# A change to a kernel

A Trainium2 kernel in raw Bass. Each change is traced through the code before it is run; then its result is given, and at the end why.

## The inputs

From the reference program:

~~~python
D_MODEL = 1024
BATCH = 1
SEQ = 512
DEPTH = 2
N_META = 16
NORM_EPS = 1e-6
SSM_D_INNER = 2 * D_MODEL
SSM_HEAD_DIM = 64
SSM_HEADS = SSM_D_INNER // SSM_HEAD_DIM
SSM_GROUPS = 4
SSM_HEADS_PER_GROUP = SSM_HEADS // SSM_GROUPS
SSM_STATE = 128
SSM_CONV = 4
SSM_CHUNK = 256
SSM_CONV_DIM = SSM_D_INNER + 2 * SSM_GROUPS * SSM_STATE
SSM_IN_DIM = SSM_D_INNER + SSM_CONV_DIM + SSM_HEADS
SB_HEAD_DIM = 64
SB_HEADS = D_MODEL // SB_HEAD_DIM
SB_WIDTH = SB_HEADS * SB_HEAD_DIM
SB_Q_BLOCK = 128
D_FF = 256 * ((8 * D_MODEL // 3 + 255) // 256)
FFN_CONV = 3
HEAD_DIM = 64
FOX_HEADS = 8
RET_HEADS = 8
FOX_WIDTH = FOX_HEADS * HEAD_DIM
RET_WIDTH = RET_HEADS * HEAD_DIM
EVEN_MIX_WIDTH = FOX_WIDTH + RET_WIDTH
FOX_Q_BLOCK = 128
RET_CHUNK = 128
EVEN_SIZES = (FOX_WIDTH, FOX_WIDTH, FOX_WIDTH, FOX_HEADS, RET_WIDTH, RET_WIDTH, RET_WIDTH, EVEN_MIX_WIDTH)
EVEN_IN = sum(EVEN_SIZES)
EVEN_SPLITS = tuple(int(v) for v in np.cumsum(EVEN_SIZES)[:-1])
NSA_HEADS = 16
def setup_inputs(seed=0):
    out = dict(first_inputs(seed))
    for name, value in second_inputs(seed + 1).items():
        if name != "x":
            out[name + "_2"] = value
    return out
def setup_inputs(seed=0):
    import zlib
    import numpy as np
    out = dict(_drawn_inputs(seed))
    spreads = {}
    factors = {'kv_norm': 4.857,
     'sb_norm': 8.0,
     'ffn_norm': 2.926,
     'ffn_conv_b': 2.876,
     'even_b_f_2': 42.352,
     'even_gn_g_2': 2.894,
     'odd_norm_g_2': 3.478,
     'odd_b_gate_2': 7.019,
     'odd_pe_k_2': 8.0,
     'odd_pe_v_2': 3.523}
    for name, (base, spread) in spreads.items():
        noise = np.random.default_rng([zlib.crc32(name.encode()), seed]).standard_normal(out[name].shape)
        drawn = base * np.exp(spread * noise) if base else spread * noise
        out[name] = jnp.asarray(drawn.astype(out[name].dtype))
    for name, factor in factors.items():
        out[name] = (out[name] * factor).astype(out[name].dtype)
    return out
~~~

## The kernel

This version passes the check below. Parts that the changes do not touch are left out, as marked.

~~~python
from contextlib import ExitStack
import numpy as np
import concourse.bass as bass
from concourse import mybir
F32 = mybir.dt.float32
ACT = mybir.ActivationFunctionType
ALU = mybir.AluOpType
AX = mybir.AxisListType
P = 128
D = 1024
KD = D // P
META = 16
S = 512
L = META + S
LH = L // 2
SKIP = META - 2
L1 = L - SKIP
BANK = 512
EPS = 1e-6
GN_EPS = 1e-5
BIG = 1e30
GROUPS = 4
HPG = 8
HEADS = 32
DI = 2048
CHUNKS = [(0, META)] + [(META + P * c, P) for c in range(4)]
CONV = 4
# ... lines 28 to 30 left out
DH = 64
# ... lines 32 to 39 left out
PIECES = 4
DK = FT // 2
FIRST = 3
WEIGHT_GAIN = {"sbk": "kv_norm", "sbv": "kv_norm", "sbq": "sb_norm"}
def layout(fields):
    at, out = 0, {}
# ... lines 46 to 61 left out
PAR_A = PARAMS["kv_norm"][0]
TABLES, N_TABLES = layout([("decay", RETH * 512), ("cmp_bias", NH * 4 * CB)])
def ssd_order():
# ... lines 65 to 106 stand in the diff
for _step in SSD:
    if _step[0] not in OFF_TILE:
        SSD_M[_step] = len(SSD_M)
# ... lines 110 to 114 left out
        SSD_UNIT[_step] = SSD_UNITS.index(_first)
# ... lines 116 to 143 left out
    at, out = 0, {}
# ... lines 145 to 166 left out
def build(nc, x_in, stream, down, params_in, tables_in, out):
    ctx = ExitStack()
    with ctx:
        def sb(name, shape):
            return ctx.enter_context(nc.sbuf_tensor(name, shape, F32))
# ... lines 172 to 179 left out
        def sem(name):
            if name not in sems:
                sems[name] = ctx.enter_context(nc.semaphore(name))
            return sems[name]
        ring, ring_at = sb_at("ring", [P, R, SLOT])
        par = sb("par", [P, N_PARAMS])
        hT = sb("hT", [P, KD, L])
        uT, uT_at = sb_at("uT", [P, KD, L])
        sq = sb("sq", [P, 2, L])
# ... lines 189 to 191 left out
        HS = 2
        HRING = ARENA - HS * SLOT
        UH = HRING - KD * L
        arena, arena_at = sb_at("arena", [P, ARENA])
# ... lines 196 to 198 left out
        PC = ctx.enter_context(nc.psum_tensor("PC", [P, 2, BANK], F32))
        PD = ctx.enter_context(nc.psum_tensor("PD", [P, 2, BANK], F32))
        def prm(name, rows=P):
            at, n = PARAMS[name]
            return par[0:rows, at:at + n]
        def carve(fields):
            at, views = 0, {}
            for name, *dims in fields:
                n = int(np.prod(dims))
                v = arena[:, at:at + n]
                if len(dims) == 2:
                    v = v.rearrange("p (a b) -> p a b", a=dims[0])
                elif len(dims) == 3:
                    v = v.rearrange("p (a b c) -> p a b c", a=dims[0], b=dims[1])
                elif len(dims) == 4:
                    v = v.rearrange("p (a b c d) -> p a b c d", a=dims[0], b=dims[1], c=dims[2])
                views[name] = v
                at += n
            assert at <= ARENA, at
            return views
# ... lines 219 to 222 left out
        for first, cols in ((0, 2 * DK * L), (UH, ARENA - UH), (NORMED, 2 * KD * L)):
# ... lines 224 to 226 left out
        def r32(ap, first=None):
            for at, cols, t in rounded[ap.tensor.name]:
                if at == first or first is None and at <= ap.offset < at + cols:
                    return bass.AP(tensor=t, offset=ap.offset - at if at else ap.offset,
                                   ap=((cols, P),) + tuple(ap.ap)[1:])
        def split(ap, first=None):
            return r32(ap, first).bitcast(F32)
# ... lines 234 to 255 left out
        ident, ones = prm("ident"), prm("ones")
        V0 = BANK - LH
# ... lines 258 to 266 left out
        raw_ready = [sem(f"raw_ready{r}") for r in range(HS)]
        ps_full = sem("ps_full")
# ... lines 269 to 294 left out
        def signal(eng, *what):
            eng.drain()
            for s in what:
                eng.sem_inc(s, 1)
# ... lines 299 to 303 left out
            return PS[(M0[stage] + j) % 2]
        def free_of(stage, j):
            return ps_free[(M0[stage] + j) % 2]
# ... lines 307 to 320 stand in the diff
        sums = PC[:, :, :].rearrange("p a b -> p (a b)")[:, V0:V0 + L]
        def x_of(g):
            return ssd["Xs"][:, g % 2, :, :]
        def y_high(g):
            return ssd["Zs"] if g == GROUPS - 1 else ssd["YH"]
        def conv_n(what, g, j):
            return [x for x in SSD if x[0] in ("B", "C", "x")].index((what, g, j))
        def conv_channels(what, g, j):
# ... lines 329 to 334 stand in the diff
                     ("U", 2, 816)])
        def sb_zone(u):
            return [slice(0, 432), slice(432, 848), slice(848, 1360)][u % 3]
# ... lines 338 to 348 left out
        def mix_parts(n):
            kind, _, part = MIX[n]
            ret = kind == "ret"
            tiles = ([(0, 0)], [(1, 0), (3, 384)], [(2, 0)]) if ret else ([(3, 0)], [(2, 0), (0, 384)], [(1, 0)])
# ... lines 353 to 489 left out
        def _(pe):
# ... lines 491 to 509 left out
            def project(stage, it, per, j, r, k_n, mcol, moving, high=None, ready=None, within=None):
                tile = tile_of(stage, j)
                width = moving.shape[2]
                v0 = first_column(width)
                cut = lambda w: w[:, 0:k_n * (DK * P if k_n == DK else SLOT) // k_n].rearrange("p (k m) -> p k m", k=k_n)
                w = cut(rest_slot(H0[stage] + r) if high is not None else ring[:, slot_of(stage, r), :])
                for k in range(k_n):
                    if within and k == k_n - 1:
                        within()
                    if ready:
                        pe.wait_ge(ready[0], (ready[1][k] if isinstance(ready[1], list) else ready[1] + k) + 1)
                    for a, b in pieces(width):
                        out_, first, last_ = tile[:, v0 + a:v0 + b], k == 0, k == k_n - 1
                        if high is None:
                            last = mm(out_, w[:, k, mcol:mcol + P], moving[:, k, a:b], start=first, stop=last_)
                        else:
                            wh = cut(high_slot(H0[stage] + r))
                            last = three(out_, w[:, k, mcol:mcol + P], wh[:, k, mcol:mcol + P], moving[:, k, a:b],
                                         high[:, k, a:b], first, last_)
                return last
# ... lines 530 to 535 left out
            def project_units(stage, units, moving, high=None, ready=None, within=None):
                first = units[0] if isinstance(units, range) else 0
                for r in units if isinstance(units, range) else range(units):
                    unit_ready(stage, 0, r)
                    for m in range(2):
                        acquire(pe, stage, 0, 2 * R, 2 * r + m)
                        new = r == first and m == 0
# ... lines 543 to 549 stand in the diff
                return pick[0:96, h:h + 1].to_broadcast([96, P])
            def pe_step(what, g, j):
                M = SSD_M.get((what, g, j))
# ... lines 553 to 568 left out
                elif what in ("B", "C", "x", "z"):
                    unit = SSD_UNIT[what, g, j]
                    unit_ready("ssd", 0, unit)
                    acquire(pe, "ssd", 0, 2, M)
                    mcol = P if what == "C" else P * (j % 2)
                    first = (sem("u0_full"), 0) if (what, g) == ("B", 0) else None
                    project("ssd", 0, 1, M, unit, KD, mcol, uT, uh, first).then_inc(ps_full, 1)
# ... lines 576 to 584 stand in the diff
                        nc.tensor.transpose(t[0:n, 32 * c:32 * c + 32], ssd_dt["dt"][0:32, at:at + n], ident[0:32, 0:32])
                        last = nc.tensor.transpose(t[0:n, BANK + 32 * c:BANK + 32 * c + 32], acs_keep[0:32, at:at + n],
                                                   ident[0:32, 0:32])
# ... lines 588 to 594 left out
                elif what == "bt":
                    pe.wait_ge(sem("bc_full"), 2 * g + 2)
                    nc.tensor.transpose(t[0:META, BANK:BANK + P], Bs[:, 0:META], ident)
                    for c in range(1, 5):
                        at, n = CHUNKS[c]
# ... lines 600 to 609 stand in the diff
                    for e in range(HPG):
                        last = mm(t[:, e * META:(e + 1) * META], sel(g, e), acs_parts[0:96, 0:META], start=True, stop=True)
# ... lines 612 to 620 stand in the diff
                        at, n = CHUNKS[c]
                        for q in range(4):
                            last = nc.tensor.transpose(t[0:n, i * BANK + q * P:i * BANK + (q + 1) * P],
                                                       x_of(g)[:, q, at:at + n], ident)
                    last.then_inc(ps_full, 1)
# ... lines 626 to 666 stand in the diff
                n = ffn_width(i)
                for half, part in enumerate("ab"):
# ... lines 669 to 706 left out
            def sb_scores(u):
# ... lines 708 to 714 left out
                def hide(e, a, q0, q1):
                    return mm(sb_z(u, e)[:, a:a + q1 - q0], ident_b[:, :], hidden_b[:, q0:q1], start=False, stop=True,
                              skip_group_check=True)
# ... lines 718 to 785 left out
            project_units("wo", 4, ol[:, :, SKIP:], oh[:, :, SKIP:], (sem("oT_full"), 0))
# ... lines 787 to 1008 left out
        def _(act):
# ... lines 1010 to 1042 left out
            def high_part(stage, it, r):
# ... lines 1044 to 1049 left out
                act.wait_ge(raw_ready[h % HS], it * (R // HS) * 16 + 16 * (h // HS + 1))
                if real in WEIGHT_GAIN:
                    for k in range(KD):
                        cols = slice(256 * k, 256 * k + 256)
                        last = A(r32(high_slot(h)[:, cols]), raw_slot(h)[:, cols], ACT.Copy,
                                 scale=prm(WEIGHT_GAIN[real])[:, k:k + 1])
                    last.then_inc(sem("high_full"), 1)
                else:
                    A(r32(high_slot(h)[:, 0:width]), raw_slot(h)[:, 0:width], ACT.Copy).then_inc(sem("high_full"), 1)
# ... lines 1059 to 1071 left out
            for k in range(KD):
                if k % 2 == 0:
                    act.wait_ge(sem(f"x_in{k // 2}"), 16)
                A(r32(uh[:, k, :]), hT[:, k, :], ACT.Copy, scale=prm("ssd_norm")[:, k:k + 1]).then_inc(sem("uh0_full"), 1)
                if k >= 2:
                    act.wait_ge(sem("sum_seen"), k - 1)
                A(sq[:, k % 2, :], hT[:, k, :], ACT.Square).then_inc(sem("square_full"), 1)
            high_part("ssd", 0, 1)
            def act_step(what, g, j):
                M = SSD_M.get((what, g, j))
                t = PS[M % 2] if M is not None else None
                free = ps_free[M % 2] if M is not None else None
                if what == "dt":
                    act.wait_ge(sem("sum0_full"), 1)
                    A(sd[:, :], sums, ACT.Sqrt, bias=prm("eps"), scale=1.0 / D)
                    signal(act, sem("sd0_full"))
# ... lines 1088 to 1093 left out
                    act.drain()
                    A(dtt, dtt, ACT.Ln, bias=1.0)
                    signal(act, sem("sp_full"))
# ... lines 1097 to 1103 stand in the diff
                    A(ssd["Zs"][:, j, :], ssd["Zs"][:, j, :], ACT.Silu).then_inc(sem("z_done"), 1)
# ... lines 1105 to 1114 stand in the diff
                    A(ssd["Btok"][:, 1:5, :].rearrange("p a b -> p (a b)"), t[:, 0:BANK], ACT.Copy)
# ... lines 1116 to 1138 stand in the diff
            for step in SSD:
                act_step(*step)
                if step[0] == "s" and step[1] == GROUPS - 1:
                    hand_over("ffn0", hT, step[2], uh)
            def ffn_act(i):
# ... lines 1144 to 1146 left out
                for half, part in enumerate("ab"):
                    stage = f"ffn{i}{part}"
                    n0 = DK * (2 * i + half)
                    for r in range(DK):
# ... lines 1151 to 1160 left out
                        if half == 0 and r < 2:
                            for k in range(4 * r, 4 * r + 4):
                                act.wait_ge(sem("n_raw"), 8 * i + k + 1)
                                A(r32(uh2[:, k, 0:n], NORMED), sq[:, k % 2, 0:n], ACT.Copy).then_inc(sem("nh_full"), 1)
# ... lines 1165 to 1171 left out
            def evacuate_v(stage, n_units, tokens, dst, done):
                tt = -(-tokens // P)
                for r in range(n_units):
                    for t in range(tt):
                        n = min(P, tokens - t * P)
                        tile_wait(act, stage, 0, 2, r * tt + t)
                        A(dst[0:n, t, 256 * r:256 * (r + 1)], tile_of(stage, r * tt + t)[0:n, 0:256], ACT.Copy,
                          scale=rstd_t[0:n, t:t + 1]).then_inc(free_of(stage, r * tt + t), 1)
                    high_next(stage, 0, r)
                signal(act, sem(done))
# ... lines 1182 to 1187 left out
            def sb_softplus(u):
                for e in range(2):
                    a_ = sbm["A"][:, e, sb_zone(u)]
                    act.wait_ge(sem("z_top"), 2 * u + e + 1)
                    A(a_, a_, ACT.Exp).then_inc(sem("z_exp"), 1)
# ... lines 1193 to 1262 left out
                A(r32(yh[:, k, :], 0), sq[:, c % 2, 0:S], ACT.Copy).then_inc(sem("y_high"), 1)
# ... lines 1264 to 1361 left out
        def _(dve):
# ... lines 1363 to 1443 left out
            def per_head(a, n):
                return a.rearrange("p (h d) -> p h d", h=HPG)
            def of_heads(a, n, c, g):
                return a[0:n, c, g * HPG:(g + 1) * HPG].unsqueeze(2).to_broadcast([n, HPG, DH])
            def three_parts():
# ... lines 1449 to 1466 left out
                signal(dve, sem("parts_full"))
            def dve_step(what, g, j):
                M = SSD_M.get((what, g, j))
                t = PS[M % 2] if M is not None else None
                free = ps_free[M % 2] if M is not None else None
                if what == "dt":
# ... lines 1473 to 1476 left out
                    dtv, dtt, dt = (ssd_dt[n][0:32, :] for n in ("dtv", "dtt", "dt"))
# ... lines 1478 to 1481 left out
                    signal(dve, sem("dtv_full"), ps_free[dt_M % 2])
                elif what in ("B", "C", "x"):
                    n, tile = conv_n(what, g, j), conv_channels(what, g, j)
                    w = lambda k: prm("conv_w")[:, tile * CONV + k:tile * CONV + k + 1]
                    cv = ssd["cv"][:, n % 2, :]
                    dve.drain()
                    dve.wait_ge(ps_full, M + 1)
# ... lines 1489 to 1498 left out
                    last.then_inc(sem("sconv_full"), 1)
                    if (what, g, j) == ("B", 0, 0):
                        dtv, dtt, dt = (ssd_dt[n][0:32, :] for n in ("dtv", "dtt", "dt"))
# ... lines 1502 to 1508 stand in the diff
                                                        dtv[:, at:at + n], 0.0, ALU.mult, ALU.add)
                        last.then_inc(sem("acs_full"), 1)
                elif what == "z":
                    dve.wait_ge(ps_full, M + 1)
                    V.tensor_tensor(Zs[:, j, :], t[:, V0:V0 + L], rstd[:, :], ALU.mult)
# ... lines 1514 to 1520 stand in the diff
                    V.tensor_copy(ssd["dtT"][0:META, 0, :], t[0:META, 0:32])
                    V.tensor_copy(ssd["dtT"][:, 1:5, :], t[:, 32:160].rearrange("p (a b) -> p a b", a=4))
                    V.tensor_copy(ssd["acsT"][0:META, 0, :], t[0:META, BANK:BANK + 32])
                    V.tensor_copy(ssd["acsT"][:, 1:5, :], t[:, BANK + 32:BANK + 160].rearrange("p (a b) -> p a b", a=4))
                    signal(dve, sem("acsT_full"), free)
                elif what == "end":
                    dve.wait_ge(ps_full, M + 1)
                    V.tensor_tensor(ssd["w2"][0:META, 0, :], t[0:META, 0:32], ssd["acsT"][0:META, 0, :], ALU.subtract)
                    V.tensor_tensor(ssd["w2"][:, 1:5, :], t[:, 32:160].rearrange("p (a b) -> p a b", a=4),
                                    ssd["acsT"][:, 1:5, :], ALU.subtract).then_inc(sem("wdiff_full"), 1)
                    dve.wait_ge(sem("w2_exp"), 1)
                    V.tensor_tensor(ssd["w2"][0:META, 0, :], ssd["w2"][0:META, 0, :], ssd["dtT"][0:META, 0, :], ALU.mult)
                    V.tensor_tensor(ssd["w2"][:, 1:5, :], ssd["w2"][:, 1:5, :], ssd["dtT"][:, 1:5, :], ALU.mult)
                    dve.drain()
                    dve.wait_ge(sem("dc_full"), 1)
                    three_parts()
                elif what == "gram":
                    dve.wait_ge(sem("loaded_b"), 16)
                    dve.wait_ge(ps_full, M + 1)
                    V.tensor_tensor(ssd["Gm0"][0:META, :], t[0:META, BANK:BANK + META], prm("mask_sl", META)[:, 0:META],
                                    ALU.mult)
                    V.tensor_tensor(ssd["Gm"][:, :, :], t[:, 0:BANK].rearrange("p (a b) -> p a b", a=4),
                                    prm("mask_sl").unsqueeze(1).to_broadcast([P, 4, P]), ALU.mult).then_inc(free, 1)
                elif what == "l0":
                    dve.wait_ge(ps_full, M + 1)
                    V.tensor_tensor(L0[0:META, :, :], t[0:META, 0:HPG * META].rearrange("p (h l) -> p h l", h=HPG),
# ... lines 1547 to 1560 stand in the diff
                    dve.wait_ge(ps_full, M + 1)
                    if j == 0:
                        V.tensor_copy(S_[:, 0, :], t[:, 0:BANK]).then_inc(free, 1)
                    else:
                        V.tensor_tensor(per_head(S_[:, j, :], P), per_head(S_[:, j - 1, :], P),
                                        of_heads(ssd["dC"], P, j, g), ALU.mult)
# ... lines 1567 to 1606 stand in the diff
                                           t[:, BANK - META:BANK - META + L], ALU.mult, ALU.add).then_inc(free, 1)
                    dve.wait_ge(sem("z_done"), 4 * g + j + 1)
                    dve.drain()
# ... lines 1610 to 1638 stand in the diff
                    take_over("ffn0", hT, step[2] - 1, uT, uh)
            take_over("ffn0", hT, KD - 1, uT, uh)
            gained = [(stage, r) for stage in WEIGHT_GAIN for r in range(4)]
            def gained_rest(n):
                stage, r = gained[n]
                dve.wait_ge(sem("high_full"), H0[stage] + r + 1)
                rest, raw, top = (slot(H0[stage] + r) for slot in (rest_slot, raw_slot, high_slot))
# ... lines 1646 to 1749 left out
                    V.tensor_scalar(sbm["A"][:, e, sb_zone(u)], sb_z(u, e), TOP, None, ALU.min).then_inc(sem("z_top"), 1)
# ... lines 1751 to 1831 left out
                dve.wait_ge(sem("y_high"), c + 1)
# ... lines 1833 to 1937 left out
            for n in range(len(ODD) + 4):
                if n < len(ODD) and ODD[n][0] == "pair":
                    f, _ = odd_before(n)
                    dve.wait_ge(sem("ns_t"), 2 * f + 1)
                    V.tensor_copy(od["PT"][:, f % 2, 0, :], PC[:, 0, :]).then_inc(sem("ns_c0"), 1)
# ... lines 1943 to 1945 left out
                if n >= 2 and n - 2 < len(ODD) and ODD[n - 2][0] == "pair" and ODD[n - 2][2] == 4:
                    t = ODD[n - 2][1]
                    dve.wait_ge(sem("no_full"), t + 1)
                    V.tensor_tensor(sq[:, t % 2, 0:S], PD[:, t % 2, :], od["z"][:, t, :], ALU.mult).then_inc(sem("ny_raw"), 1)
# ... lines 1950 to 1960 left out
        def _(pool):
            G = nc.gpsimd
            pool.wait_ge(loaded, 16)
            def rest(h, width):
                low, raw, high = (slot(h) for slot in (rest_slot, raw_slot, high_slot))
# ... lines 1966 to 1969 left out
            def piece(h, n):
                low, raw, high = (slot(h) for slot in (rest_slot, raw_slot, high_slot))
                if n == 0:
                    pool.wait_ge(sem("high_full"), h + 1)
                cut = slice(SLOT // PIECES * n, SLOT // PIECES * (n + 1))
                last = G.tensor_tensor(r32(low[:, cut]), raw[:, cut], split(high[:, cut]), ALU.subtract)
                if n == PIECES - 1:
                    last.then_inc(sem("rest_full"), 1)
            def rests(first, last, skip=0, units=None):
                names = [stage for stage, _ in STREAM if stage in RUN_OF]
                for stage in names[names.index(first):names.index(last) + 1]:
                    if stage in WEIGHT_GAIN:
                        continue
                    width, n = width_of(stage), dict(STREAM)[stage]
                    a = skip if stage == first else 0
                    b = units if units and stage == last else n
                    def body(it, count):
                        for r in range(count):
                            pool.wait_ge(sem("high_full"), it * R + H0[stage] + r + 1)
                            rest(H0[stage] + r, width)
                    if (a, b) == (0, n):
                        steps(pool, n, R, body)
                    else:
# ... lines 1993 to 1999 stand in the diff
                if zone == 0:
                    if j:
# ... lines 2002 to 2006 left out
                    G.tensor_tensor(u_[:, 272:416], sp_[:, 128:272], u_[:, 0:144], ALU.add).then_inc(sem("later"), 1)
                else:
                    G.tensor_copy(u_[:, 416:544], sp_[:, 432:560])
                    pool.wait_ge(sem("later"), 4 * j + e + 1)
                    G.tensor_tensor(u_[:, 544:816], sp_[:, 560:832], u_[:, 144:416], ALU.add).then_inc(sem("later"), 1)
# ... lines 2012 to 2080 left out
    cols = lambda w, a, n, step=256: [tile_w(w, KD, a + step * u, a + step * (u + 1)) for u in range(n)]
    units = []
    for what, g, j in SSD_UNITS:
# ... lines 2084 to 2115 left out
        at, n = PARAMS[name]
# ... lines 2117 to 2124 left out
    order = np.concatenate([np.arange(DI, DI + 1024), np.arange(DI)])
# ... lines 2126 to 2171 left out
    bias = np.where(ok[:, None], -slopes[None, :, None, None] * (t - c_end).astype(f)[:, None], f(-BIG))
# ... lines 2173 to 2188 left out
~~~

## The check

Each version is built for the chip and then run in the instruction-level simulator with its race detector on. The run must end, and the outputs must be finite and agree with the reference within bounds. A version can fail by a data race, a semaphore race, a deadlock, NaN or inf, wrong values, a read of memory that it has not written, or a refusal by the build. The simulator fills memory that was never written with NaN and refuses most reads of bytes that still belong to an earlier tile.

## Change 1, to the kernel above

~~~diff
--- before.py
+++ after.py
@@ -65,42 +65,42 @@
     def projections(g):
         return [("B", g, 0), ("C", g, 0)] + [("x", g, j) for j in range(4)]
     def through(g, tiles):
-        out = []
+        out = [("carry", g, 0)]
         for e in range(HPG):
-            out += [("weigh", g, e)] + ([("decay", g, e + 1)] if e + 1 < HPG else []) + tiles.get(e, [])
+            out += [("weigh", g, e)] + ([("decay", g, e + 1), ("carry", g, e + 1)] if e + 1 < HPG else []) + tiles.get(e, [])
             out += [("spread", g, e + 2)] if e + 2 < HPG else []
-            out += [("diag", g, e), ("gather", g, e)]
-        return out
+            if e and e % 2 == 0:
+                out += [("pair", g, e // 2 - 1)]
+            elif e > 1:
+                out += [("low", g, e // 2 - 1)]
+        return out + [("pair", g, HPG // 2 - 1)]
     def states(g, after):
         out = []
-        for n, step in enumerate([("st", g, 0), ("st", g, 1), ("st", g, 2), ("st", g, 3), ("yo", g, 0), ("yo", g, 1)]):
-            out += [step] + after.get(n, [])
+        for n in range(4):
+            out += [("st", g, n)] + after.get(n, [])
         return out
-    def outputs(g):
-        return [("y0", g, 0)] + [("yt", g, q) for q in range(4)] + [("ga", g, 0)]
     order = [("dt", 0, 0), ("stat", 0, 0)] + projections(0) + [("dtt", 0, 0), ("z", 0, 0), ("end", 0, 0)]
     order += [("bt", 0, 0), ("gram", 0, 0), ("l0", 0, 0), ("z", 0, 1), ("xt", 0, 0), ("xt", 0, 1), ("xt", 0, 2)]
     order += [("spread", 0, 0), ("spread", 0, 1), ("decay", 0, 0)]
     B, C, x0, x1, x2, x3 = ([p] for p in projections(1))
-    order += states(0, {0: [("z", 0, 2)], 1: [("z", 0, 3)], 4: x0, 5: x1}) + through(0, {0: B, 2: C, 4: x2, 6: x3})
+    order += states(0, {0: B, 1: C, 2: [("z", 0, 2)]}) + through(0, {0: [("z", 0, 3)], 1: x0, 3: x1, 5: x2, 7: x3})
     for g in range(1, GROUPS):
         last = g == GROUPS - 1
-        z = [("z", g, j) for j in range(4)]
+        z = [[("z", g, j)] for j in range(4)]
         s = [[("s", g - 1, m)] for m in range(8)]
-        order += outputs(g - 1) + z[0:1] + [("gs", g - 1, 0), ("bt", g, 0), ("gram", g, 0), ("l0", g, 0), ("rc", g - 1, 0)]
-        order += z[1:2] + [("xt", g, 0), ("xt", g, 1)] + z[2:3] + [("nm", g - 1, 0), ("xt", g, 2)]
-        order += [("spread", g, 0), ("spread", g, 1)]
+        order += z[0] + [("ga", g - 1, 0), ("low", g - 1, 3), ("bt", g, 0), ("gs", g - 1, 0), ("gram", g, 0), ("l0", g, 0)]
+        order += [("rc", g - 1, 0)] + z[1] + [("xt", g, 0), ("xt", g, 1)] + z[2] + [("xt", g, 2), ("spread", g, 0), ("spread", g, 1)]
         if last:
-            order += [("decay", g, 0)] + states(g, {1: s[0], 3: s[1], 5: s[2]}) + through(g, {0: z[3:4], 3: s[3]})
-            order += outputs(g) + s[4] + s[5] + [("gs", g, 0)] + s[6] + s[7] + [("rc", g, 0), ("nm", g, 0)]
+            order += [("decay", g, 0)] + states(g, dict(enumerate(s[0:3])))
+            order += through(g, {0: z[3], 1: s[3], 2: s[4], 3: s[5], 5: s[6], 7: s[7]})
         else:
-            order += z[3:4] + [("decay", g, 0)]
-            order += states(g, {0: s[0], 1: s[1], 2: s[2], 3: s[3], 4: s[4], 5: s[5]})
-            ahead = [[p] for p in projections(g + 1)]
-            order += through(g, dict(enumerate([s[6], s[7]] + ahead)))
-    return order + [("s", GROUPS - 1, m) for m in range(8)]
+            B, C, x0, x1, x2, x3 = ([p] for p in projections(g + 1))
+            order += z[3] + [("decay", g, 0)] + states(g, {0: s[0], 1: s[1] + B, 2: s[2], 3: s[3] + C})
+            order += through(g, {0: s[4] + s[5], 1: s[6], 2: s[7], 3: x0, 4: x1, 5: x2, 7: x3})
+    g = GROUPS - 1
+    return order + [("ga", g, 0), ("low", g, 3), ("gs", g, 0), ("rc", g, 0)] + [("s", g, m) for m in range(8)]
 SSD = ssd_order()
-OFF_TILE = ("spread", "decay", "weigh", "diag", "gather", "ga", "rc", "nm", "stat")
+OFF_TILE = ("spread", "decay", "weigh", "carry", "low", "ga", "gs", "rc", "stat")
 SSD_M = {}
 SSD_UNIT = {}
 SSD_UNITS = []
@@ -307,14 +307,13 @@
         def acquire(eng, stage, it, per, j):
             assert per % 2 == 0 or isinstance(it, int) and it == 0
             eng.wait_ge(free_of(stage, j), it * (per // 2) + (M0[stage] + j) // 2 + 1)
-        ssd = carve([("Xs", 2, 4, L), ("YH", 4, L), ("Zs", 4, L), ("Bs", L), ("Cs", L), ("acs", L), ("pick", 32),
-                     ("dtT", 5, 32), ("acsT", 5, 32), ("w2", 5, 32), ("dC", 5, 32), ("eacs", 5, 32),
+        ssd = carve([("Xs", 2, 4, L), ("YH", 4, L), ("Zs", 4, L), ("Bs", L), ("Cs", 2, L), ("acs", L), ("pick", 32),
+                     ("dtT", 5, 32), ("acsT", 5, 32), ("w2", 5, 32), ("dC", 5, 32),
                      ("Btok", 5, P), ("Gm", 4, P), ("Gm0", 16), ("S", 4, 512), ("Dm", 2, 512), ("L0", HPG, 16),
-                     ("raw", CONV - 1 + L), ("cv", 2, L), ("ea", 1), ("xdt", 5, 512), ("ytok", 5, 512),
+                     ("raw", CONV - 1 + L), ("cv", 2, L), ("ea", 1), ("xdt", 5, 512), ("xw2", 4, 512),
                      ("GA", L)])
         ssd_dt = {n: ssd["Zs"][:, i, :] for i, n in enumerate(("dtv", "dtt", "dt", "one"))}
-        xdt, ytok = ssd["xdt"], ssd["ytok"]
-        xw2 = ytok
+        xdt, xw2 = ssd["xdt"], ssd["xw2"]
         acs_keep = ssd_dt["dtt"][0:32, :]
         acs_parts = rounded_at("acs_parts", ssd["acs"].offset, L)
         pick = rounded_at("pick", ssd["pick"].offset, 32)
@@ -329,6 +328,12 @@
             return {"B": g, "C": GROUPS + g, "x": 2 * GROUPS + 4 * g + j}[what]
         def last_of_unit(step):
             return step[0] == "C" or step[0] in ("x", "z") and step[2] % 2 or step[0] == "s" and step[2] % 4 == 3
+        def carries(e):
+            return xw2[:, e % 4, :]
+        def spread_of(e):
+            return (PC, PD)[e // 2 % 2][:, e % 2, :]
+        def squares(g, j):
+            return [ssd["cv"][:, 0, :], ssd["cv"][:, 1, :], ssd["raw"][:, 0:L], ssd["Bs"]][j] if g == GROUPS - 1 else ssd["Zs"][:, j, :]
         def decays(e):
             return ssd["Dm"][:, e % 4, :] if e % 4 < 2 else sq[:, e % 4 - 2, 0:512]
         sbm = carve([("kT", 8, L), ("qT", 8, L), ("v", 5, D), ("W", 2, SBW), ("A", 2, SBW), ("SP", 2, SBW),
@@ -543,7 +548,7 @@
                         project(stage, 0, 2 * R, 2 * r + m, r, KD, m * P, moving, high, ready if new else None,
                                 within if new else None).then_inc(ps_full, 1)
             HALVES = [(0, LH), (LH, L)]
-            Bs, Cs, Btok, S_ = ssd["Bs"], ssd["Cs"], ssd["Btok"], ssd["S"]
+            Bs, Btok, S_ = ssd["Bs"], ssd["Btok"], ssd["S"]
             w_dt = prm("w_dt").rearrange("p (k m) -> p k m", k=KD)
             def sel(g, e):
                 h = HPG * g + e
@@ -576,9 +581,10 @@
                 elif what == "s":
                     unit = SSD_UNIT[what, g, j]
                     unit_ready("ssd", 0, unit)
-                    pe.wait_ge(sem("yn_full"), 4 * g + 4)
                     acquire(pe, "ssd", 0, 2, M)
-                    project("ssd", 0, 1, M, unit, 4, P * (j % 4), x_of(g), y_high(g)).then_inc(ps_full, 1)
+                    project("ssd", 0, 1, M, unit, 4, P * (j % 4), x_of(g), y_high(g),
+                            (sem("yn_full"), 4 * g) if j == 0 else None,
+                            (lambda: gate_stats(g)) if (g, j) == (GROUPS - 1, 0) else None).then_inc(ps_full, 1)
                 elif what == "dtt":
                     pe.wait_ge(sem("acs_full"), 1)
                     for c, (at, n) in enumerate(CHUNKS):
@@ -600,10 +606,10 @@
                         last = nc.tensor.transpose(t[:, (c - 1) * P:c * P], Bs[:, at:at + n], ident)
                     last.then_inc(ps_full, 1)
                 elif what == "gram":
-                    mm(t[0:META, BANK:BANK + META], Bs[:, 0:META], Cs[:, 0:META], start=True, stop=True)
+                    mm(t[0:META, BANK:BANK + META], Bs[:, 0:META], ssd["Cs"][:, g % 2, 0:META], start=True, stop=True)
                     for c in range(1, 5):
                         at, n = CHUNKS[c]
-                        last = mm(t[:, (c - 1) * P:c * P], Bs[:, at:at + n], Cs[:, at:at + n], start=True, stop=True)
+                        last = mm(t[:, (c - 1) * P:c * P], Bs[:, at:at + n], ssd["Cs"][:, g % 2, at:at + n], start=True, stop=True)
                     last.then_inc(ps_full, 1)
                 elif what == "l0":
                     pe.wait_ge(sem("parts_full"), 1)
@@ -612,9 +618,12 @@
                     last.then_inc(ps_full, 1)
                 elif what == "spread":
                     n = HPG * g + j
-                    if n >= 2:
-                        pe.wait_ge(sem("dm_full"), n - 1)
-                    mm(PC[:, j % 2, :], sel(g, j), acs_parts[0:96, META:L], start=True, stop=True).then_inc(sem("pc_full"), 1)
+                    if n >= 4:
+                        pe.wait_ge(sem("dm_full"), n - 3)
+                        pe.wait_ge(sem("e_full"), n - 3)
+                    if j == 0 and g:
+                        pe.wait_ge(sem("gsd_full"), g)
+                    mm(spread_of(j), sel(g, j), acs_parts[0:96, META:L], start=True, stop=True).then_inc(sem("pc_full"), 1)
                 elif what == "xt":
                     pe.wait_ge(sem("x_full"), 4 * g + 4)
                     for i, c in enumerate(([0], [1, 2], [3, 4])[j]):
@@ -626,41 +635,34 @@
                 elif what == "st":
                     n = CHUNKS[j][1]
                     pe.wait_ge(sem("btok_full"), g + 1)
-                    pe.wait_ge(sem("xw_full"), 5 * g + j + 1)
+                    pe.wait_ge(sem("xw_full"), 4 * g + j + 1)
                     mm(t[:, 0:BANK], Btok[0:n, j, :], xw2[0:n, j, :], start=True, stop=True).then_inc(ps_full, 1)
-                elif what == "yo":
-                    for i in range(2):
-                        c = 1 + 2 * j + i
-                        pe.wait_ge(sem("state_full"), 4 * g + c)
-                        last = mm(t[:, i * BANK:(i + 1) * BANK], Cs[:, CHUNKS[c][0]:CHUNKS[c][0] + P], S_[:, c - 1, :],
-                                  start=True, stop=True)
+                elif what == "pair":
+                    pe.wait_ge(sem("m0_full"), g + 1)
+                    pe.wait_ge(sem("state_full"), 4 * g + 4)
+                    heads = [(2 * j + i, t[DH * i:DH * i + DH, :], slice(DH * (2 * j + i), DH * (2 * j + i) + DH)) for i in range(2)]
+                    for e, out_, cols in heads:
+                        mm(out_[:, BANK - META:BANK], xdt[0:META, 0, cols], ssd["L0"][0:META, e, :], start=True, stop=True)
+                    pe.wait_ge(sem("mt_full"), HPG * g + 2 * j + 2)
+                    for c in range(4):
+                        for e, out_, cols in heads:
+                            mm(out_[:, BANK + c * P:BANK + c * P + P], xdt[:, c + 1, cols], decays(e)[:, c * P:(c + 1) * P],
+                               start=True, stop=False, skip_group_check=True)
+                    pe.wait_ge(sem("cw_full"), HPG * g + 2 * j + 2)
+                    for c in range(4):
+                        for e, out_, cols in heads:
+                            last = mm(out_[:, BANK + c * P:BANK + c * P + P], S_[:, c, cols], carries(e)[:, c * P:(c + 1) * P],
+                                      start=False, stop=True, skip_group_check=True)
                     last.then_inc(ps_full, 1)
-                elif what == "diag":
-                    n = HPG * g + j
-                    pe.wait_ge(sem("mt_full"), n + 1)
-                    pe.wait_ge(sem("pd_free"), n + 1)
-                    for c in range(4):
-                        last = mm(PD[:, j % 2, c * DH:(c + 1) * DH], decays(j)[:, c * P:(c + 1) * P],
-                                  xdt[:, c + 1, j * DH:(j + 1) * DH], start=True, stop=True)
-                    last.then_inc(sem("pd_full"), 1)
-                elif what == "y0":
-                    pe.wait_ge(sem("m0_full"), g + 1)
-                    for e in range(HPG):
-                        last = mm(t[0:META, e * DH:(e + 1) * DH], ssd["L0"][0:META, e, :],
-                                  xdt[0:META, 0, e * DH:(e + 1) * DH], start=True, stop=True)
-                    last.then_inc(ps_full, 1)
-                elif what == "yt":
-                    pe.wait_ge(sem("ytok_full"), g + 1)
-                    for c in range(1, 5):
-                        nc.tensor.transpose(t[:, BANK + (c - 1) * P:BANK + c * P], ytok[:, c, j * P:(j + 1) * P], ident)
-                    last = nc.tensor.transpose(t[:, BANK - META:BANK], ytok[0:META, 0, j * P:(j + 1) * P],
-                                               ident[0:META, 0:META])
-                    last.then_inc(ps_full, 1)
-                elif what == "gs":
-                    pe.wait_ge(sem("ga_full"), g + 1)
-                    for a, b in HALVES:
-                        last = mm(t[:, V0 + a:V0 + b], ones, ssd["GA"][:, a:b], start=True, stop=True)
-                    last.then_inc(ps_full, 1)
+                elif what == "gs" and g < GROUPS - 1:
+                    gate_stats(g)
+            def gate_stats(g):
+                pe.wait_ge(sem("dm_full"), HPG * g + HPG)
+                pe.wait_ge(sem("e_full"), HPG * g + HPG)
+                pe.wait_ge(sem("ga_full"), g + 1)
+                for a, b in HALVES:
+                    last = mm(sums[:, a:b], ones, ssd["GA"][:, a:b], start=True, stop=True)
+                last.then_inc(sem("gs_full"), 1)
             for step in SSD:
                 pe_step(*step)
             def ffn_pe(i):
@@ -1097,7 +1099,7 @@
                 elif what in ("B", "C", "x"):
                     n = conv_n(what, g, j)
                     act.wait_ge(sem("sconv_full"), n + 1)
-                    dst = {"B": ssd["Bs"], "C": ssd["Cs"]}.get(what, x_of(g)[:, j, :])
+                    dst = {"B": ssd["Bs"], "C": ssd["Cs"][:, g % 2, :]}.get(what, x_of(g)[:, j, :])
                     A(dst, ssd["cv"][:, n % 2, :], ACT.Silu).then_inc(sem("x_full" if what == "x" else "bc_full"), 1)
                 elif what == "z":
                     act.wait_ge(sem("zraw_full"), 4 * g + j + 1)
@@ -1105,10 +1107,10 @@
                 elif what == "end":
                     act.wait_ge(sem("wdiff_full"), 1)
                     act.wait_ge(sem("loaded_b"), 16)
-                    A(ssd["w2"][0:META, 0, :], ssd["w2"][0:META, 0, :], ACT.Exp)
-                    A(ssd["w2"][:, 1:5, :], ssd["w2"][:, 1:5, :], ACT.Exp).then_inc(sem("w2_exp"), 1)
-                    A(ssd["dC"][:, :, :], t[:, 0:160].rearrange("p (a b) -> p a b", a=5), ACT.Exp).then_inc(free, 1)
-                    A(ssd["eacs"][:, 1:5, :], ssd["acsT"][:, 1:5, :], ACT.Exp).then_inc(sem("dc_full"), 1)
+                    A(ssd["w2"][0:META, 0, :], ssd["w2"][0:META, 0, :], ACT.Exp, scale=-1.0)
+                    A(ssd["w2"][:, 1:5, :], ssd["w2"][:, 1:5, :], ACT.Exp, scale=-1.0).then_inc(sem("w2_exp"), 1)
+                    A(ssd["dC"][:, :, :], t[:, 0:160].rearrange("p (a b) -> p a b", a=5), ACT.Exp, scale=-1.0)
+                    signal(act, sem("dc_full"), free)
                 elif what == "bt":
                     act.wait_ge(ps_full, M + 1)
                     A(ssd["Btok"][0:META, 0, :], t[0:META, BANK:BANK + P], ACT.Copy)
@@ -1116,23 +1118,27 @@
                     signal(act, sem("btok_full"), free)
                 elif what == "l0":
                     act.wait_ge(sem("l0_full"), g + 1)
-                    A(ssd["L0"][0:META, :, :], ssd["L0"][0:META, :, :], ACT.Exp).then_inc(sem("l0_exp"), 1)
+                    A(ssd["L0"][0:META, :, :], ssd["L0"][0:META, :, :], ACT.Exp, scale=-1.0).then_inc(sem("l0_exp"), 1)
                 elif what == "decay":
                     act.wait_ge(sem("dm_full"), HPG * g + j + 1)
-                    A(decays(j), decays(j), ACT.Exp).then_inc(sem("dm_exp"), 1)
-                elif what == "yt":
+                    for c in range(4):
+                        x = decays(j)[:, c * P:(c + 1) * P]
+                        last = A(x, x, ACT.Exp, scale=-1.0, bias=ssd["acsT"][:, c + 1, g * HPG + j:g * HPG + j + 1])
+                    last.then_inc(sem("dm_exp"), 1)
+                elif what == "carry":
+                    behind = ("st", g, 3) if j < 4 else ("pair", g, (j - 4) // 2)
+                    act.wait_ge(ps_full, SSD_M[behind] + 1)
+                    act.wait_ge(sem("pc_full"), HPG * g + j + 1)
+                    A(carries(j), spread_of(j), ACT.Exp, scale=-1.0).then_inc(sem("e_full"), 1)
+                elif what == "pair":
+                    x = x_of(g)[:, j, :]
                     act.wait_ge(sem("y2_full"), 4 * g + j + 1)
-                    if j >= 2:
-                        act.wait_ge(sem("ga_seen"), 3 * g + j - 1)
-                    A(sq[:, j % 2, :], x_of(g)[:, j, :], ACT.Square).then_inc(sem("gsq_full"), 1)
+                    A(squares(g, j), x, ACT.Square).then_inc(sem("gsq_full"), 1)
+                    A(r32(y_high(g)[:, j, :], 0), x, ACT.Copy, scale=prm("gate_norm")[:, 4 * g + j:4 * g + j + 1]
+                      ).then_inc(sem("yh_full"), 1)
                 elif what == "gs":
-                    act.wait_ge(ps_full, M + 1)
-                    A(ssd["GA"], t[:, V0:V0 + L], ACT.Sqrt, bias=prm("eps"), scale=1.0 / 512)
-                    signal(act, sem("gsd_full"), free)
-                elif what == "rc":
-                    for q in range(4):
-                        act.wait_ge(sem("y3_full"), 4 * g + q + 1)
-                        A(r32(y_high(g)[:, q, :], 0), x_of(g)[:, q, :], ACT.Copy).then_inc(sem("yh_full"), 1)
+                    act.wait_ge(sem("gs_full"), g + 1)
+                    A(ssd["GA"], sums, ACT.Sqrt, bias=prm("eps"), scale=1.0 / 512).then_inc(sem("gsd_full"), 1)
                 if what in ("B", "C", "x", "z", "s") and last_of_unit((what, g, j)):
                     act.wait_ge(ps_full, M + 1)
                     high_part("ssd", 0, SSD_UNIT[what, g, j] + HS)
@@ -1502,7 +1508,7 @@
                         dve.wait_ge(sem("sp_full"), 1)
                         V.scalar_tensor_tensor(dt, dtv, 0.0, dtt, ALU.max, ALU.add)
                         dve.drain()
-                        V.tensor_scalar(dtv, dt, ssd["ea"][0:32, :], -1.0, ALU.mult, ALU.mult)
+                        V.tensor_scalar(dtv, dt, ssd["ea"][0:32, :], None, ALU.mult)
                         dve.drain()
                         for at, n in CHUNKS:
                             last = V.tensor_tensor_scan(acs_keep[:, at:at + n], ssd_dt["one"][0:32, at:at + n],
@@ -1514,7 +1520,10 @@
                     signal(dve, sem("zraw_full"), free)
                 elif what == "s":
                     dve.wait_ge(ps_full, M + 1)
-                    V.tensor_tensor(hT[:, j, :], hT[:, j, :], t[:, V0:V0 + L], ALU.add)
+                    t = t[:, V0:V0 + L]
+                    V.tensor_tensor(t, t, GA, ALU.mult)
+                    dve.drain()
+                    V.tensor_tensor(hT[:, j, :], hT[:, j, :], t, ALU.add)
                     signal(dve, free, *([h_upd] if g == GROUPS - 1 else []))
                 elif what == "dtt":
                     dve.wait_ge(ps_full, M + 1)
@@ -1547,14 +1556,15 @@
                                     ssd["acsT"][0:META, 0, g * HPG:(g + 1) * HPG].unsqueeze(2).to_broadcast(
                                         [META, HPG, META]), ALU.subtract).then_inc(free, 1)
                     dve.drain()
-                    V.tensor_scalar(L0[0:META, :, :], L0[0:META, :, :], 0.0, None, ALU.min).then_inc(sem("l0_full"), 1)
+                    V.tensor_scalar(L0[0:META, :, :], L0[0:META, :, :], 0.0, None, ALU.max).then_inc(sem("l0_full"), 1)
                 elif what == "xt":
                     dve.wait_ge(ps_full, M + 1)
                     for i, c in enumerate(([0], [1, 2], [3, 4])[j]):
                         n = CHUNKS[c][1]
                         x = per_head(t[0:n, i * BANK:(i + 1) * BANK], n)
-                        V.tensor_tensor(per_head(xw2[0:n, c, :], n), x, of_heads(ssd["w2"], n, c, g), ALU.mult
-                                        ).then_inc(sem("xw_full"), 1)
+                        if c < 4:
+                            V.tensor_tensor(per_head(xw2[0:n, c, :], n), x, of_heads(ssd["w2"], n, c, g), ALU.mult
+                                            ).then_inc(sem("xw_full"), 1)
                         last = V.tensor_tensor(per_head(xdt[0:n, c, :], n), x, of_heads(ssd["dtT"], n, c, g), ALU.mult)
                     last.then_inc(free, 1)
                 elif what == "st":
@@ -1567,40 +1577,21 @@
                         dve.drain()
                         V.tensor_tensor(S_[:, j, :], S_[:, j, :], t[:, 0:BANK], ALU.add).then_inc(free, 1)
                     signal(dve, sem("state_full"))
-                elif what == "yo":
-                    dve.wait_ge(ps_full, M + 1)
-                    for i in range(2):
-                        c = 1 + 2 * j + i
-                        last = V.tensor_tensor(per_head(ytok[:, c, :], P), per_head(t[:, i * BANK:(i + 1) * BANK], P),
-                                               of_heads(ssd["eacs"], P, c, g), ALU.mult)
-                    last.then_inc(free, 1)
-                    if j == 1:
-                        dve.wait_ge(sem("l0_exp"), g + 1)
-                        V.tensor_tensor(L0[0:META, :, :], L0[0:META, :, :],
-                                        ssd["Gm0"][0:META, :].unsqueeze(1).to_broadcast([META, HPG, META]), ALU.mult
-                                        ).then_inc(sem("m0_full"), 1)
-                        dve.drain()
+                elif what == "carry" and j == 0:
+                    dve.wait_ge(sem("l0_exp"), g + 1)
+                    V.tensor_tensor(L0[0:META, :, :], L0[0:META, :, :],
+                                    ssd["Gm0"][0:META, :].unsqueeze(1).to_broadcast([META, HPG, META]), ALU.mult
+                                    ).then_inc(sem("m0_full"), 1)
                 elif what == "decay":
                     dve.wait_ge(sem("pc_full"), HPG * g + j + 1)
-                    for c in range(4):
-                        last = V.tensor_scalar(decays(j)[:, c * P:(c + 1) * P], PC[:, j % 2, c * P:(c + 1) * P],
-                                               ssd["acsT"][:, c + 1, g * HPG + j:g * HPG + j + 1], 0.0,
-                                               ALU.subtract, ALU.min)
-                    last.then_inc(sem("dm_full"), 1)
+                    V.tensor_tensor(decays(j).rearrange("p (c l) -> p c l", c=4), spread_of(j).rearrange("p (c l) -> p c l", c=4),
+                                    ssd["acsT"][:, 1:5, g * HPG + j:g * HPG + j + 1].to_broadcast([P, 4, P]), ALU.max
+                                    ).then_inc(sem("dm_full"), 1)
                 elif what == "weigh":
                     dve.wait_ge(sem("dm_exp"), HPG * g + j + 1)
                     V.tensor_tensor(decays(j), decays(j), ssd["Gm"].rearrange("p a b -> p (a b)"),
                                     ALU.mult).then_inc(sem("mt_full"), 1)
-                elif what == "gather":
-                    dve.wait_ge(sem("pd_full"), HPG * g + j + 1)
-                    y = ytok[:, 1:5, j * DH:(j + 1) * DH]
-                    V.tensor_tensor(y, y, PD[:, j % 2, 0:4 * DH].rearrange("p (c d) -> p c d", c=4), ALU.add
-                                    ).then_inc(sem("pd_free"), 1)
-                elif what == "y0":
-                    dve.wait_ge(ps_full, M + 1)
-                    V.tensor_copy(ytok[0:META, 0, :], t[0:META, 0:BANK])
-                    signal(dve, sem("ytok_full"), free)
-                elif what == "yt":
+                elif what == "pair":
                     x = x_of(g)[:, j, :]
                     dve.wait_ge(ps_full, M + 1)
                     V.scalar_tensor_tensor(x, x, prm("d_skip")[:, 4 * g + j:4 * g + j + 1],
@@ -1610,29 +1601,22 @@
                     V.tensor_tensor(x, x, Zs[:, j, :], ALU.mult).then_inc(sem("y2_full"), 1)
                     if j == 2:
                         dve.wait_ge(sem("gsq_full"), 4 * g + 2)
-                        V.tensor_tensor(GA, sq[:, 0, :], sq[:, 1, :], ALU.add)
-                        dve.drain()
-                        dve.sem_inc(sem("ga_seen"), 2)
+                        V.tensor_tensor(GA, squares(g, 0), squares(g, 1), ALU.add)
+                elif what == "low":
+                    x = x_of(g)[:, j, :]
+                    dve.wait_ge(sem("yh_full"), 4 * g + j + 1)
+                    V.scalar_tensor_tensor(r32(x, 0), x, prm("gate_norm")[:, 4 * g + j:4 * g + j + 1], split(y_high(g)[:, j, :], 0),
+                                           ALU.mult, ALU.subtract).then_inc(sem("yn_full"), 1)
                 elif what == "ga":
                     for q in range(2, 4):
                         dve.wait_ge(sem("gsq_full"), 4 * g + q + 1)
-                        V.tensor_tensor(GA, GA, sq[:, q % 2, :], ALU.add)
                         dve.drain()
-                    dve.sem_inc(sem("ga_seen"), 1)
-                    dve.sem_inc(sem("ga_full"), 1)
+                        last = V.tensor_tensor(GA, GA, squares(g, q), ALU.add)
+                    last.then_inc(sem("ga_full"), 1)
                 elif what == "rc":
                     dve.wait_ge(sem("gsd_full"), g + 1)
                     V.reciprocal(GA, GA)
                     dve.drain()
-                    for q in range(4):
-                        x = x_of(g)[:, q, :]
-                        V.scalar_tensor_tensor(x, x, prm("gate_norm")[:, 4 * g + q:4 * g + q + 1], GA,
-                                               ALU.mult, ALU.mult).then_inc(sem("y3_full"), 1)
-                elif what == "nm":
-                    for q in range(4):
-                        x = x_of(g)[:, q, :]
-                        dve.wait_ge(sem("yh_full"), 4 * g + q + 1)
-                        V.tensor_tensor(r32(x, 0), x, split(y_high(g)[:, q, :], 0), ALU.subtract).then_inc(sem("yn_full"), 1)
             for step in SSD:
                 dve_step(*step)
                 if step[0] == "s" and step[1] == GROUPS - 1 and step[2]:
@@ -1993,7 +1977,22 @@
                         for r in range(a, b):
                             pool.wait_ge(sem("high_full"), H0[stage] + r + 1)
                             rest(H0[stage] + r, width)
-            rests("ssd", "wo", units=HS)
+            for h in range(HS):
+                for n in range(PIECES):
+                    piece(h, n)
+            def pool_step(what, g, j):
+                if what == "carry":
+                    n = HPG * g + j
+                    pool.wait_ge(sem("e_full"), n + 1)
+                    G.tensor_tensor(carries(j), carries(j), ssd["Cs"][:, g % 2, META:L], ALU.mult).then_inc(sem("cw_full"), 1)
+                elif what in ("B", "C", "x", "z", "s"):
+                    h = SSD_UNIT[what, g, j] + HS
+                    if last_of_unit((what, g, j)):
+                        for n in range(PIECES):
+                            piece(h, n)
+            for step in SSD:
+                pool_step(*step)
+            rests("ffn0a", "wo", skip=HS, units=HS)
             def sb_later(j, e, zone):
                 sp_, u_ = sbm["SP"][:, e, :], sbm["U"][:, e, :]
                 pool.wait_ge(sem("sp_full2"), 6 * j + 2 * zone + e + 1)
~~~

### Trace

1. Hunks in order.
- `through`/`states`/order: adds `carry`, `pair`, `low`; moves B, C, x, z and s tiles.
- `OFF_TILE`: `gs` leaves the PS tiles.
- carve: `Cs` gets two slots, `eacs` and `ytok` go, `xw2` [4,512] arrives. There is still one `GA`.
- Helpers: `carries` (xw2 slot e%4), `spread_of` (PC/PD, four banks), `squares`.
- PE: `s` takes per-k `yn_full` and `gate_stats`. `spread` waits on `dm_full`, `e_full`, `gsd_full`. `pair` writes banks 0 and 1 of a PS tile. `gs` goes to `sums` in PC.
- ACT: signs flip, `carry` is new, `pair` squares and rounds, `gs` takes a square root of `sums`.
- DVE: `s` multiplies by GA. `decay` uses max. `pair`, `low`, `ga`, `rc` are reshaped.
- Pool: `piece` per unit, and `carry` multiplies by Cs.

2. Signs. `dtv` is now dt times ea, without -1, so acs is positive. w2 is exp(-(end-acs)), dC is exp(-end). The decay takes max(spread, acsT), then exp(-x + acsT), which is exp(min(0, acsT - spread)). L0 uses max 0, then exp with scale -1. Each matches the old formula with the sign turned over. `eacs` is replaced by exp(-spread) on the C side. The algebra holds.

3. Are the four spread banks safe? e = 0,1 use PC[0], PC[1]; 2,3 use PD; 4 is PC[0] again. Spread n waits for `dm_full` and `e_full` at n-3. For n=4 that is 1 and 1, so both readers of head 0 are done. For (1,0), n=8, it is 5 and 5, and `gsd_full` >= 1 protects the overlap with `sums`. DVE `decay` and ACT `carry` both read the bank, and the PSUM page of the Trainium skill makes even two reads a collision. ACT reaches `carry` j only after its own `decay` j waited for `dm_full` >= 8g+j+1, so DVE's read has completed. No collision.

4. carries(j), slot j%4. For j<4 ACT waits for `("st", g, 3)`, the last reader of xw2 on an in-order PE. j=4 and 5 wait for pair 0, which read slots 0 and 1; j=6 and 7 wait for pair 1. Positions: pair 0 is at e=2, carry 4 at e=3; pair 1 at e=4, carry 6 at e=5. No cycle. Pool waits for `e_full`, PE for `cw_full` at 8g+2j+2. Group g+1's `xt` writes follow DVE's wait for pair 3. Closed.

5. decays(4) on DVE at e=3 overwrites slot 0 after DVE waited for pair 0's `ps_full` at e=2. Heads 6 and 7 follow pair 1 in the same way. Closed.

6. Cs, Xs, YH, Zs. Group g+1's C goes to the other Cs slot. x(g+1,0) at e=3 follows s(g-1,7) at e=2 in the middle groups. ACT's YH write in pair 0 needs `y2_full`, which DVE posts after evacuating s(g-1,7). For g=0..2 the squares sit in Zs; z(g+1,0) is rewritten after pair 2 consumed Zs[0], and z 2 comes after `ga`. Last group: cv, raw and Bs have no later conv writer. Closed.

7. Pool: `piece(h)` waits for `high_full` h+1, which ACT posts at the same unit's end step. Both streams use the same order, so Pool's carries are delayed but not cycled. HS initial units plus one per unit end reach HS slots into ffn0a, matching `skip=HS`. Closed.

8. `pair` in PSUM. Per head the output is 64 partitions, two full quadrants, and bank 1. For c = 0,1,2,3 the matmul has `start=True` at columns c*128. By the PSUM page, a first_mm clears the written bits of the whole bank in those quadrants. After c=0 bits 0..127 are set; c=1 clears them and sets 128..255; after c=3 only 384..511 remain set. The second loop has `start=False`: for c = 0,1,2 the bits are clear at first touch, so `S_`·carry overwrites the xdt·decay term; only c=3 adds. `skip_group_check=True` suggests that no group check stands in the way. `mm` itself is left out, but its start argument is the group flag. If that flag lowers as named, three chunks in four lose the diagonal term in every group: finite wrong values, seen only at the comparison.

9. GA's lifetime. Writers: pair j=2 (`V.tensor_tensor(GA, squares(g, 0), squares(g, 1), ALU.add)`), `ga`, ACT `gs`, `rc`. New reader: `s`, `V.tensor_tensor(t, t, GA, ALU.mult)`. Middle group g=1: s(0,4), s(0,5) at e=0, s(0,6) at e=1, s(0,7) at e=2, and pair 2 at e=6. Good. Last group g=3: `{0: z[3], 1: s[3], 2: s[4], 3: s[5], 5: s[6], 7: s[7]}`. The end of the stream is: e=5 s(2,6), low 1; e=6 weigh 6, decay 7, carry 7, pair(3,2); e=7 weigh 7, s(2,7), low 2; pair 3. So pair(3,2) replaces group 2's reciprocal with a partial sum of squares before s(2,7) multiplies by it. This is wrong data whatever the timing.

10. Is that write even ordered with the read? DVE after the GA add: weigh 7 waits for `dm_exp` and issues one multiply; then s(2,7) waits for `ps_full` and reads GA. The GA add has no `then_inc` and no `dve.drain()` behind it. PE's s(2,7) reuses the tile of s(2,6), freed before the add, so its `ps_full` does not follow the add either. `dm_exp` for head 7 comes from decay 7, issued before pair 2. The VectorE page says that the automatic DRAIN does not make a same-engine read after write safe. One intervening op hid staleness in its measurement, but that is not a semaphore order. The removed `yo` code also drained before `gather` reread ytok across an intervening op, and `ga` drains before it reads GA. Hence the read at s(2,7) is an unordered read after write that a race detector can report during the run.

11. Other DVE dependencies. `s` drains between t and hT. `rc` drains after the reciprocal. `low` waits for `yh_full`, which follows `y2_full`. `ga` drains before each add. In `carry` 0, L0 comes through `l0_exp`, and Gm0 was drained in `l0`. These close.

12. Last group's statistics: `gate_stats(3)` runs inside s(3,0) before k=3. It needs `dm_full` 32, `e_full` 32 and `ga_full` 4, all posted ahead of DVE's `low` 3 and of `rc`. No deadlock.

13. Weighing. Two value faults (steps 8 and 9) would appear at the final comparison. Step 10's missing order on GA would be met earlier, in the last group, independent of schedule if the detector treats undrained same-engine accesses as unordered. The forecast is a data race on GA, with wrong values as the alternative.

Verdict before the run: it fails with a data race (chance of passing: 4 in 100).

### Result

The version failed with a data race.

~~~text
RaceCondition: Single-core race (core 0)
READ(arena) without proper synchronization with prior op WRITE(arena) which is DVE instruction #433, but this READ is only synchronized with DVE instructions through #431.
Prior Instruction I-20503 : DVE TensorTensor wait:S[gsq_full]>=14 out=[dt.float32@arena_set+21796:[[30864, 128], [1, 528]]] in=[dt.float32@arena_set+16131:[[30864, 128], [1, 528]], dt.float32@arena_set+16659:[[30864, 128], [1, 528]]] op=AluOpType.add 
Current Instruction I-20507 : DVE TensorTensor wait:S[ps_full]>=122 out=[dt.float32@PS1_set+248:[[1024, 128], [1, 528]]] in=[dt.float32@PS1_set+248:[[1024, 128], [1, 528]], dt.float32@arena_set+21796:[[30864, 128], [1, 528]]] op=AluOpType.mult 
~~~

## Trying a fix

Steps 9 and 10 hold: I-20503 is pair(3,2)'s GA add and I-20507 is s(2,7)'s multiply by GA. A drain would only order the wrong value, so here s(2,7) is moved ahead of pair(3,2). Step 8's bit clearing is mended too, by closing each chunk before the next one opens.

~~~diff
--- before.py
+++ after.py
@@ -93,5 +93,5 @@
         if last:
             order += [("decay", g, 0)] + states(g, dict(enumerate(s[0:3])))
-            order += through(g, {0: z[3], 1: s[3], 2: s[4], 3: s[5], 5: s[6], 7: s[7]})
+            order += through(g, {0: z[3], 1: s[3], 2: s[4], 3: s[5], 4: s[6], 5: s[7]})
         else:
             B, C, x0, x1, x2, x3 = ([p] for p in projections(g + 1))
@@ -645,10 +645,9 @@
                         mm(out_[:, BANK - META:BANK], xdt[0:META, 0, cols], ssd["L0"][0:META, e, :], start=True, stop=True)
                     pe.wait_ge(sem("mt_full"), HPG * g + 2 * j + 2)
+                    pe.wait_ge(sem("cw_full"), HPG * g + 2 * j + 2)
                     for c in range(4):
                         for e, out_, cols in heads:
                             mm(out_[:, BANK + c * P:BANK + c * P + P], xdt[:, c + 1, cols], decays(e)[:, c * P:(c + 1) * P],
                                start=True, stop=False, skip_group_check=True)
-                    pe.wait_ge(sem("cw_full"), HPG * g + 2 * j + 2)
-                    for c in range(4):
                         for e, out_, cols in heads:
                             last = mm(out_[:, BANK + c * P:BANK + c * P + P], S_[:, c, cols], carries(e)[:, c * P:(c + 1) * P],
~~~

s(2,7) now stands at e=5, ahead of pair(3,2) at e=6, so all of group 2's products read its reciprocal. Unit order and the number of tiles stay the same. In pair, each S_ product follows its own xdt product while the bits are set; the earlier cw_full wait depends only on work before this pair, so no cycle arises. Left-out weight-slot code and a numerical fault so far hidden remain the risks. Chance of passing: 82 in 100.

The patched version passed the check.

The run confirms that the patched order and `pair` pass together; nothing was run on a chip. The order hunk cures the clobbered GA, since s(2,7) now reads it before pair(3,2). It gives up the s tile at e=7. The `pair` hunk gives up starting the xdt products before `cw_full` arrives. It was not tested alone, so step 8's fault is not proven by any run.

## Why change 1 failed

The message shows the deciding rule of the detector: a DVE read after a DVE write needs proven completion, and neither the automatic DRAIN nor one intervening op counts as that. On a chip the VectorE page measured that one intervening op removed the staleness, so there the wrong value in GA is the surer fault. Before the change no `s` step read GA: `rc` drained and multiplied by it at once, and the next write of GA, in `yt` 2 of the next group, came later. On a chip the failing order would give wrong values even with perfect completion order (not run).

The trace in hindsight. The forecast was right. Step 9 found the clobbered GA in the last group, and step 10 decided the case by showing that nothing orders the add before s(2,7)'s read. The message agrees: s(2,7) waits for `ps_full` at 122, so counted from one it is tile 122, pair(3,2) is tile 121 and s(2,6) is tile 120. s(2,7) thus reuses the tile of s(2,6), freed before the add.

Step 8's fault follows from the PSUM page, but rests on the left-out `mm`. The first run stopped before any comparison, and the patched version no longer has that order, so the fault itself stays not run. Step 9's wrong factor is absent there too. The result settles step 10's doubt: the detector wants more than an intervening op on DVE.

To carry over. When a scale buffer such as GA gains a later reader and tiles of two groups are interleaved, write out each group's order separately, the last one above all, and check that the next group's first write comes after the final read. Also check that a completion wait or drain lies between any DVE write and a later DVE read of the same bytes.
